# A change to a kernel

A Trainium2 kernel in raw Bass. Each change is traced through the code before it is run; then its result is given, and at the end why.

## The inputs

From the reference program:

~~~python
D_MODEL = 1024
BATCH = 1
SEQ = 256
DEPTH = 1
DEC_BATCH = 8
DEC_SEQ = 8
PAST_LEN = 2048
PAGE_SIZE = 128
GLA_HEADS = 4
GLA_DK = D_MODEL // 8
GLA_DV = D_MODEL // 4
GLA_KEY = GLA_HEADS * GLA_DK
GLA_VAL = GLA_HEADS * GLA_DV
GATE_RANK = 16
GATE_NORMALIZER = 16.0
GLA_CHUNK = 64
RMS_EPS = 1e-6
POOL_GROUPS = 4
POOL_WIDTH = D_MODEL // 2
POOL_GC = POOL_WIDTH // POOL_GROUPS
POOL_WINDOWS = (2, 4, 8, 16)
POOL_WMAX = 16
POOL_BUF = POOL_WMAX - 1
N_EXPERTS = 32
TOP_K = 4
D_FF = D_MODEL
SWIGLU_LIMIT = 7.0
GLU_ALPHA = 1.702
MOE_BLOCK = 128
LN_EPS = 1e-5
DEEPNORM_ALPHA = (2.0 * DEPTH) ** 0.25
DEEPNORM_BETA = (8.0 * DEPTH) ** -0.25
IN_SIZES = (GLA_KEY, GLA_KEY, GLA_VAL, GATE_RANK, GLA_VAL, POOL_WIDTH, D_MODEL, D_MODEL)
N_IN = sum(IN_SIZES)
kernel_name = 'gla_pool_gated_moe_deepnorm_step'
~~~

The reference program's inputs, by name, type and shape:

~~~text
x_prompt: float32 [1, 256, 1024]
x_sample: float32 [8, 8, 1024]
state_gla: float32 [1, 8, 4, 128, 256]
state_pool: float32 [1, 8, 15, 512]
w_in: float32 [1, 1024, 5648]
w_gk2: float32 [1, 16, 512]
b_gk: float32 [1, 512]
gla_norm_w: float32 [1, 256]
w_branch_gla: float32 [1, 1024, 1024]
w_pool_grp: float32 [1, 4, 128, 128]
pool_scale: float32 [1, 512]
w_branch_pool: float32 [1, 512, 1024]
b_gates: float32 [1, 2048]
w_out: float32 [1, 1024, 1024]
ln1_g: float32 [1, 1024]
ln1_b: float32 [1, 1024]
w_router: float32 [1, 1024, 32]
b_router: float32 [1, 32]
w_gu: float32 [1, 32, 1024, 2048]
b_gu: float32 [1, 32, 2048]
w_down: float32 [1, 32, 1024, 1024]
b_down: float32 [1, 32, 1024]
ln2_g: float32 [1, 1024]
ln2_b: float32 [1, 1024]
~~~

## The kernel

This version passes the check below. Parts that the changes do not touch are left out, as marked.

~~~python
from contextlib import ExitStack
import concourse.bass as bass
from concourse import mybir
D = 1024
KC = D // 128
NP, B, L = 256, 8, 8
NS = B * L
NT = NP + NS
HEADS, DK, DV = 4, 128, 256
C = 64
PBUF = 15
NE, TOPK = 32, 4
CAP = 64
PASSES = NT // CAP
RANKS = 24
# ... lines 16 to 18 left out
TILES = [(0, 128), (128, 128), (256, 64)]
# ... lines 20 to 25 left out
SLOTS = (MORE_AT + MORE) // 2
# ... lines 27 to 36 left out
UP_UNITS, DOWN_UNITS = KC // 2, KC // 4
EXP_UNITS = UP_UNITS + DOWN_UNITS
# ... lines 39 to 63 left out
UNIT_SEQ = {unit_at(n): n for n in range(NE * EXP_UNITS)}
PERIOD = 4
# ... lines 66 to 103 left out
BB = 7680
# ... lines 105 to 122 left out
ARENA = MISC + 64
Y = 0
RK = 3072
GW = 3552
# ... lines 127 to 149 stand in the diff
LOW0 = 17408
MORE_SLOTS = 18432
LN2 = MORE_SLOTS
def build(nc, x_p, x_s, state_gla, state_pool, w_gk2, w_grp,
# ... lines 154 to 160 left out
    ds = bass.ds
    with ExitStack() as ctx:
        def sem(name):
            return ctx.enter_context(nc.semaphore(name))
        f32r = mybir.dt.float32r
        with nc.sbuf_tensor("under_x", [128, G], f32), nc.sbuf_tensor("x_alone", [128, KC * NT], f32) as x_alone:
            pass
        with nc.sbuf_tensor("arena_r", [128, ARENA], f32r) as ar_r, \
                nc.sbuf_tensor("ring_r", [128, MORE_AT, UNIT], f32r) as ring_r:
            pass
        ar = ctx.enter_context(nc.sbuf_tensor("arena", [128, ARENA], f32))
# ... lines 172 to 174 left out
        n_later = ctx.enter_context(nc.sbuf_tensor("n_later", [1, 8], i32))
        ps = [ctx.enter_context(nc.psum_tensor(f"bank{i}", [128, 512], f32)) for i in range(8)]
        def reg(at, n, *dims, p=128, p0=0):
            v = ar[p0:p0 + p, at:at + n]
            if len(dims) == 1:
                v = v.rearrange("p (a b) -> p a b", a=dims[0])
            if len(dims) == 2:
                v = v.rearrange("p (a b c) -> p a b c", a=dims[0], b=dims[1])
            return v
        def cst(name, p=128, n=None):
            at, full = CST[name]
            return ar[0:p, CONST + at:CONST + at + (n or full)]
        ident = cst("ident")
        def reg_r(at, n, dim):
            return ar_r[:, at:at + n].rearrange("p (a b) -> p a b", a=dim)
# ... lines 190 to 198 left out
        bb = reg(BB, HEADS * NT, HEADS)
# ... lines 200 to 227 left out
        LATER_AT = SLOTS - EXP_UNITS
# ... lines 229 to 233 left out
        bdn_parts = ar_r[0:3 * NE, RES:RES + D]
        gw3 = reg(SG, 9 * NE, 3, 3)
        gwt = ar_r[0:3 * NE, GWT:GWT + NT]
        bgu = reg(BGU, 512, 16)
        cols = reg(COLS, 26)
        dec = reg(DEC, 48, HEADS)
        brt = reg(BR, NE)
        y = reg(Y, 3 * D, 3)
# ... lines 242 to 259 stand in the diff
        msk = reg(MSK, 3 * NE, 3)
        lg = reg(LG, 3 * NE, 3)
        mx = reg(MX, 8)
        oh = reg(RT, 3 * TOPK * NE, 3, TOPK)
        lists = ar[0:1, LISTS:LISTS + 2 * NID]
        found = ar[0:1, LISTS + 2 * NID:LISTS + 4 * NID]
# ... lines 266 to 319 left out
        merged = sem("merged")
# ... lines 321 to 344 left out
        act_step = sem("act_step")
        onehot_early = sem("onehot_early")
        onehot_ready = sem("onehot_ready")
# ... lines 348 to 353 stand in the diff
        res_high = sem("res_high")
        gathered = sem("gathered")
        xgt_ready = sem("xgt_ready")
        slots_turned = sem("slots_turned")
        slot_ready = sem("slot_ready")
# ... lines 359 to 365 left out
        act_ready = sem("act_ready")
        res_ready = sem("res_ready")
        pieces = sem("pieces")
        added = sem("added")
        blk = sem("blk_step")
        def full(name):
            n = NO[name]
            return bank_full[n % 8], n // 8 + 1
# ... lines 374 to 422 left out
        def landed_later(pos, b):
            s = POSITIONS[pos]
            return filled[s], b * 16 + 16 * (MIX_FILLS[s] + NE * EXP_UNITS // SLOTS + 1)
# ... lines 426 to 429 left out
        ex = [ps[(i + EX0) % 8] for i in range(8)]
        block = ctx.enter_context(nc.Block())
        @block.sync
        def _(sp):
# ... lines 434 to 449 left out
            def next_unit(n, m=None):
                was_up, e, j = unit_at(n - SLOTS)
                count = e * (UP_UNITS if was_up else DOWN_UNITS) + j + 1
                if m is not None:
                    count = m * (PERIOD * (UP_UNITS if was_up else DOWN_UNITS)) + count
                sp.wait_ge(up_used if was_up else down_used, count)
# ... lines 456 to 466 left out
            first = UNIT_SEQ[(True, 3, 0)]
# ... lines 468 to 476 left out
            count = sp.value_load(n_later[0:1, 0:1], min_val=0, max_val=RANKS)
            with sp.If(count > 0):
                with sp.Fori(0, count) as b:
                    e = sp.value_load(later[0:1, 1, ds(b, 1)], min_val=0, max_val=NE - 1)
                    sp.wait_ge(down_used, b * DOWN_UNITS + NE * DOWN_UNITS)
# ... lines 482 to 494 left out
        def _(pool):
# ... lines 496 to 523 left out
            for t, (t0, n) in enumerate(TILES):
                src = x_p[0, t0:t0 + n, :] if t < 2 else x_s.rearrange("b s d -> (b s) d")
                pool.dma_start(xr[0:n, t, :], src).then_inc(x_again, 16)
# ... lines 527 to 535 stand in the diff
            pool.dma_start(ln2[0], ln2_g[0:1, :].broadcast_to([128, D])).then_inc(ln2_in, 16)
            pool.dma_start(ln2[1], ln2_b[0:1, :].broadcast_to([128, D])).then_inc(ln2_in, 16)
            pool.wait_ge(stored, 16 * 2)
            pool.wait_ge(ln2_in, 32)
            for t in range(2):
                pool.wait_ge(y_scaled, t + 1)
                for half in range(2):
                    part = y[:, t, half * 512:(half + 1) * 512]
# ... lines 544 to 546 left out
        def _(pe):
            mm = nc.tensor.matmul
            def claim(name):
                n = NO[name]
                if n >= 8:
                    pe.wait_ge(bank_free[n % 8], n // 8)
                return ps[n % 8]
# ... lines 554 to 556 left out
            def weights_times(kind, i, rhs, chunks=KC, per_unit=2, between=None):
# ... lines 558 to 561 left out
                f0 = (i % per_unit) * 128
# ... lines 563 to 643 left out
            for h in range(HEADS):
                outs = [claim(("o", h, vc)) for vc in range(2)]
                pe.wait_ge(ss_in[h], 16)
                def old_states(vc):
                    def one(b):
                        s0 = NP + b * L
# ... lines 650 to 656 left out
                for half in range(2):
                    o = claim(("kv", h, half))
                    for c2 in range(2):
                        p0 = half * C
# ... lines 661 to 667 left out
                for vc in range(2):
                    o = outs[vc]
                    f0 = h * DV + vc * 128
# ... lines 671 to 715 left out
            for g in range(4):
                pe.wait_ge(po_ready, g + 2)
                o = claim(("grp", g))
                mm(o[:, 0:NT], wgrp[:, g, :], po[:, g, :], start=True, stop=True).then_inc(full(("grp", g))[0], 1)
# ... lines 720 to 724 left out
            def turn_h(t, h_count):
                n = TILES[t][1]
                for half in range(2):
                    pe.wait_ge(h_ready, h_count + half)
                    o = claim(("ht", t, half))
                    for c in range(4):
                        f0 = (4 * half + c) * 128
                        last = nc.tensor.transpose(o[:, c * n:(c + 1) * n], hrow[0:n, t, f0:f0 + 128], ident[0:n, 0:n])
                    last.then_inc(full(("ht", t, half))[0], 1)
            def router(t, ht_count):
# ... lines 735 to 739 left out
                last.then_inc(full(("lg", t))[0], 1)
            def ranks(t, mask_count):
# ... lines 742 to 744 left out
                for s in before:
                    n = TILES[s][1]
                    mm(o[:, 0:NE], cst("ones", p=n), msk[0:n, s, :], start=s == ORDER[0], stop=False)
                n = TILES[t][1]
                mm(o[:, 0:NE], cst("upto", p=n), msk[0:n, t, :], start=not before, stop=True)\
                    .then_inc(full(("rk", t))[0], 1)
            def released(i):
                n = (i + EX0) % 8
                pe.wait_ge(bank_free[n], LAST_USE[n])
# ... lines 754 to 765 stand in the diff
            samples_times("out", 1, ga)
            for j in range(4):
# ... lines 768 to 775 left out
            tokens_times("out", 2, 1, ga)
            ranks(0, 3)
# ... lines 778 to 813 stand in the diff
                    pos, landing = where(j)
                    pe.wait_ge(*landing)
                    w = slot_view(pos).rearrange("p (c n) -> p c n", c=2)
                    for c in range(2):
# ... lines 818 to 824 stand in the diff
                    if j % 2 and between:
                        between[j // 2]()
            def turn_up(idx):
                pe.wait_ge(hg_ready, idx + 1)
                for c in range(4):
                    nc.tensor.transpose(ex[2][:, c * 128:(c + 1) * 128], hg[:, c * 128:(c + 1) * 128], ident)
                pe.wait_ge(hu_ready, idx + 1)
                for c in range(4):
                    last = nc.tensor.transpose(ex[3][:, c * 128:(c + 1) * 128], hu[:, c * 128:(c + 1) * 128], ident)
                last.then_inc(turned, 1)
            def expert_down(idx, where, between=None):
                pe.wait_ge(act_ready, idx + 1)
                for j in range(DOWN_UNITS):
                    pos, landing = where(j)
                    pe.wait_ge(*landing)
                    w = slot_view(pos).rearrange("p (c n) -> p c n", c=4)
                    for c in range(4):
                        for side in range(2):
                            last = mm(ex[4][side * CAP:(side + 1) * CAP, :], actt[:, 4 * j + c, :],
                                      w[:, c, side * 512:(side + 1) * 512], start=j == 0 and c == 0,
                                      stop=j == DOWN_UNITS - 1 and c == 3)
                    last.then_inc(down_used, 1)
                    if j == 0 and between is not None:
                        between()
            def units(is_up, e, m=None):
                def where(j):
# ... lines 851 to 857 stand in the diff
                    t, half = i // 2, i % 2
                    t0 = (0, 128, NT - 128)[t]
# ... lines 860 to 888 stand in the diff
                first_gather(ORDER[2:], half, False).then_inc(gathered, 1)
            released(0)
            released(1)
            expert_up(units(True, 0), 0, gathers=1)
            pe.wait_ge(soft4_done, 1)
            o = claim(("gwt",))
            for t, (t0, n) in enumerate(TILES):
                last = nc.tensor.transpose(o[0:3 * NE, t0:t0 + n], gw3[0:n, t, :, :].rearrange("p a e -> p (a e)"), ident[0:n, 0:n])
            last.then_inc(full(("gwt",))[0], 1)
# ... lines 898 to 901 left out
            for t in range(3):
                t0 = (0, 128, NT - 128)[t]
                for i in range(2):
                    mm(ex[2 + 2 * t + i][:, :], gwt[:, t0:t0 + 128], bdn_parts[:, i * 512:(i + 1) * 512],
                       start=True, stop=True).then_inc(yb_full, 1)
# ... lines 907 to 933 stand in the diff
            steps = [0]
            def link(ins):
# ... lines 936 to 938 left out
            def high_part(n, half):
                act.wait_ge(filled[n % RING], 16 * (n // RING + 1))
                raw, hi, _ = parts(n)
                A(half_of(hi, half), half_of(raw, half), ACT.Copy).then_inc(high_ready, 1)
# ... lines 943 to 946 left out
            for i in range(4):
                act.wait_ge(x_in[i // 2], 16)
                A(xt[0][:, 2 * i:2 * i + 2, :], x_raw[:, 2 * i:2 * i + 2, :], ACT.Copy).then_inc(xt_high, 1)
# ... lines 950 to 952 left out
            A(wlr_parts[0].rearrange("p c (r n) -> p c r n", n=16), wlr.unsqueeze(2).broadcast_to([128, KC, 8, 16]),
              ACT.Copy).then_inc(wlr_high, 1)
            high_part(1, 0)
            high_part(1, 1)
            for i in range(4):
                act.wait_ge(*full(("k", i)))
                A(k[:, i, :], bank(("k", i))[:, 0:NT], ACT.Copy).then_inc(freed(("k", i)), 1)
                high_after(("k", i))
            act.wait_ge(*full(("lr",)))
            A(lrt, bank(("lr",))[0:16, 0:NT], ACT.Copy).then_inc(lr_ready, 1)
# ... lines 963 to 972 left out
            A(ee[:, :, :], ee[:, :, :], ACT.Ln, bias=1.0).then_inc(soft_ready, 1)
            act.wait_ge(xt_ready, KC // 2)
# ... lines 975 to 983 left out
            A(qe[:, :, :], bb[:, :, :], ACT.Exp, scale=1.0 / 16).then_inc(exp_ready, 1)
            A(ke[:, :, :], bb[:, :, :], ACT.Exp, scale=-1.0 / 16).then_inc(exp_ready, 1)
            A(eb[:, :, :], ee[:, :, :], ACT.Exp, scale=1.0 / 16).then_inc(exp_ready, 1)
            A(bl[:, :, :], bl[:, :, :], ACT.Exp, scale=1.0 / 16).then_inc(exp_ready, 1)
            for j in range(1, 4):
                keep_v(j)
            for t, (t0, n) in enumerate(TILES):
                act.wait_ge(*full(("kt", t)))
                A(klt[0:n, t, :], bank(("kt", t))[0:n, :], ACT.Copy).then_inc(klt_ready, 1)
# ... lines 993 to 998 left out
            for h in range(HEADS):
                for i in (2 * h, 2 * h + 1):
                    act.wait_ge(*full(("g", i)))
                    A(gs[:, i, :], bank(("g", i))[:, 0:NT], ACT.Sigmoid).then_inc(sig_ready, 1)
# ... lines 1003 to 1005 left out
                for vc in range(2):
                    act.wait_ge(*full(("o", h, vc)))
                    A(sq[:, vc, :], bank(("o", h, vc))[:, 0:NT], ACT.Square).then_inc(sq_ready, 1)
                    A(ot[:, 2 * h + vc, :], bank(("o", h, vc))[:, 0:NT], ACT.Copy).then_inc(freed(("o", h, vc)), 1)
# ... lines 1010 to 1022 left out
            for half in range(2):
                A(o_parts[0][:, 4 * half:4 * half + 4, :], ot[:, 4 * half:4 * half + 4, :], ACT.Copy).then_inc(o_high, 1)
# ... lines 1025 to 1036 left out
            for name, dst, n in ((("up",), pool_out_p, PBUF), (("us",), pool_out_s, NS)):
                act.wait_ge(*full(name))
                A(dst, bank(name)[0:n, :], ACT.Copy).then_inc(pool_out_ready, 1)
# ... lines 1040 to 1057 left out
            def turned_h(t):
                t0, n = TILES[t]
                for half in range(2):
                    act.wait_ge(*full(("ht", t, half)))
                    A(ot[:, 4 * half:4 * half + 4, t0:t0 + n],
                      bank(("ht", t, half))[:, 0:4 * n].rearrange("p (c n) -> p c n", n=n), ACT.Copy)\
                        .then_inc(ht_ready, 1)
            for i, t in enumerate(ORDER):
                n = TILES[t][1]
                act.wait_ge(var_ready, i + 1)
                A(rstd[0:n], mv[0:n, 1:2], ACT.Sqrt, bias=eps_ln[0:n]).then_inc(std_ready, 1)
                turned_h(t)
# ... lines 1070 to 1136 stand in the diff
                if t < 2:
                    act.wait_ge(y_centred, t + 1)
                    A(y[:, t, :], y[:, t, :], ACT.Copy, scale=rstd2[:, t:t + 1]).then_inc(y_scaled, 1)
        @block.vector
        def _(dve):
# ... lines 1142 to 1179 left out
            V.scalar_tensor_tensor(ee[:, :, :], bb[:, :, :], -1.0, bb[:, :, :], ALU.mult, ALU.max).then_inc(z_ready, 1)
# ... lines 1181 to 1330 left out
            for i in range(8):
                dve.wait_ge(*full(("bb", i)))
                ins = V.tensor_tensor(gb[:, i, :], gb[:, i, :], bank(("bb", i))[:, 0:NT], ALU.mult)
                ins.then_inc(freed(("bb", i)), 1)
                dve.wait_ge(freed(("bb", i)), NO[("bb", i)] // 8 + 1)
                V.tensor_tensor(ga[i], ga[i], gb[:, i, :], ALU.add).then_inc(merged, 1)
# ... lines 1337 to 1346 left out
            def centred(src, dst, n, count, gain, scale):
                dve.wait_ge(ln_step, normed[0])
                V.bn_aggr(mv[0:n], st6[0:n, :, :]).then_inc(var_ready, 1)
                dve.wait_ge(var_ready, count)
                link(V.scalar_tensor_tensor(dst, src, mv[0:n, 0:1], gain[0:n], ALU.subtract, ALU.mult))
                dve.wait_ge(std_ready, count)
                return V.reciprocal(scale, scale)
            def route(i, t):
                n = TILES[t][1]
                dve.wait_ge(*full(("lg", t)))
                link(V.tensor_tensor(lg[0:n, t, :], bank(("lg", t))[0:n, 0:NE], brt[0:n], ALU.add))
                link(V.max(mx[0:n], lg[0:n, t, :]))
                V.max_index(top_idx[0:n, :], mx[0:n], lg[0:n, t, :]).then_inc(freed(("lg", t)), 1)
                dve.wait_ge(freed(("lg", t)), NO[("lg", t)] // 8 + 1)
# ... lines 1361 to 1365 left out
                V.tensor_scalar(lg[0:n, t, 0:TOPK], mx[0:n, 0:TOPK], mx[0:n, 0:1], None, ALU.subtract)\
# ... lines 1367 to 1369 left out
            def first_onehot(t):
                n = TILES[t][1]
                dve.wait_ge(*full(("rk", t)))
                V.tensor_tensor(rank[:, t, 0:NE], bank(("rk", t))[:, 0:NE], msk[:, t, :], ALU.mult)\
# ... lines 1374 to 1381 stand in the diff
                dve.wait_ge(h_ready, 2 * i + 2)
                V.tensor_copy(h_parts[0][t][0:n, :], hrow[0:n, t, :]).then_inc(parts_step, 1)
                dve.wait_ge(parts_step, i + 1)
# ... lines 1385 to 1390 stand in the diff
                for side in range(2):
                    j = 2 * s + side
                    part = xr[0:NS, 2, j * 256:(j + 1) * 256]
                    last = V.scalar_tensor_tensor(part, part, ALPHA, bank(("outs", s))[side * NS:(side + 1) * NS, 0:256],
# ... lines 1395 to 1397 left out
                stats(xr[0:NS, 2, :], NS, s)
# ... lines 1399 to 1401 left out
            for t in range(2):
                for j in range(4):
                    dve.wait_ge(*full(("out", j, t)))
                    part = xr[:, t, j * 256:(j + 1) * 256]
# ... lines 1406 to 1412 left out
                    if j == 0:
                        V.memset(msk[NS:, 2, :], 0.0).then_inc(mask_ready, 1)
# ... lines 1415 to 1419 left out
                        first_onehot(0).then_inc(onehot_early, 1)
                link(centred(xr[:, t, :], hrow[:, t, :], 128, t + 2, ln1[0], rstd))
                scaled(hrow[:, t, :], 128, rstd, ln1[1], h_ready)
# ... lines 1423 to 1435 stand in the diff
            def gated(idx, e, base, actt_read=None):
                dve.wait_ge(turned, idx + 1)
                for i, dst in ((0, g1), (1, u1)):
                    bias = bgu[:, 8 * i:8 * i + 8, ds(e, 1)].rearrange("p (h c) a -> p h c a", h=2)
                    V.tensor_tensor(dst.rearrange("p (h c) s -> p h c s", h=2),
                                    ex[2 + i][:, :].rearrange("p (c h s) -> p h c s", h=2, s=CAP),
                                    bias.broadcast_to([128, 2, 4, CAP]), ALU.add).then_inc(blk, 1)
                dve.wait_ge(blk, base + 1)
                V.tensor_scalar(g1[:, :, :], g1[:, :, :], LIMIT, None, ALU.min).then_inc(gate_ready, 1)
                dve.wait_ge(blk, base + 2)
                V.tensor_scalar(u1[:, :, :], u1[:, :, :], LIMIT, -LIMIT, ALU.min, ALU.max).then_inc(blk, 1)
                dve.wait_ge(blk, base + 3)
                dve.wait_ge(gate_ready, idx + 1)
                V.scalar_tensor_tensor(u1[:, :, :], u1[:, :, :], 1.0, g1[:, :, :], ALU.add, ALU.mult).then_inc(blk, 1)
                dve.wait_ge(blk, base + 4)
                dve.wait_ge(swish_ready, idx + 1)
                if actt_read is not None:
                    dve.wait_ge(down_used, actt_read)
                V.tensor_tensor(actt[:, :, :], u1[:, :, :], sg[:, :, :], ALU.mult).then_inc(act_ready, 1)
            def add_pieces(pair, part):
                for i in range(3 * part, 3 * part + 3):
                    t, half = i // 2, i % 2
                    n = TILES[t][1]
# ... lines 1459 to 1491 stand in the diff
            dve.wait_ge(soft4_ready, 3)
            for t, (t0, n) in enumerate(TILES):
                last = V.reduce_sum(rsum[0:n, t:t + 1], sm[0:n, t, :], mybir.AxisListType.X)
            link(last)
            for t, (t0, n) in enumerate(TILES):
                last = V.reciprocal(rsum[0:n, t:t + 1], rsum[0:n, t:t + 1])
            link(last)
            for t, (t0, n) in enumerate(TILES):
                last = V.tensor_scalar(sm[0:n, t, :], sm[0:n, t, :], rsum[0:n, t:t + 1], None, ALU.mult)
            link(last)
            for t, (t0, n) in enumerate(TILES):
                last = V.tensor_tensor(oh[0:n, t, :, :], oh[0:n, t, :, :],
                                       sm[0:n, t, :].unsqueeze(2).broadcast_to([n, TOPK, NE]), ALU.mult)
            link(last)
            for t, (t0, n) in enumerate(TILES):
# ... lines 1507 to 1509 left out
            for t, (t0, n) in enumerate(TILES):
                last = V.tensor_copy(gw3[0:n, t, :, :], gw[0:n, t, :].unsqueeze(1).broadcast_to([n, 3, NE]))
            last.then_inc(soft4_done, 1)
            for t, (t0, n) in enumerate(TILES):
                last = V.tensor_copy(gw_parts[0][0:n, t, :], gw[0:n, t, :])
            last.then_inc(gw_step, 1)
            dve.wait_ge(gw_step, 1)
            for t, (t0, n) in enumerate(TILES):
                last = V.tensor_tensor(gw_parts[1][0:n, t, :], gw[0:n, t, :], gw_parts[0][0:n, t, :], ALU.subtract)
            last.then_inc(gw_step, 1)
# ... lines 1520 to 1524 left out
            cnt4 = bank(("cnt",))[0:1, 0:NE].unsqueeze(1).broadcast_to([1, PASSES - 1, NE])
# ... lines 1526 to 1540 left out
            dve.wait_ge(*full(("gwt",)))
            link(V.tensor_copy(gwt, bank(("gwt",))[0:3 * NE, 0:NT]))
            V.tensor_tensor(gwt[2 * NE:, :], bank(("gwt",))[2 * NE:3 * NE, 0:NT], gwt[2 * NE:, :], ALU.subtract)\
# ... lines 1544 to 1565 stand in the diff
                    b = dve.snap(loop)
# ... lines 1567 to 1576 stand in the diff
            dve.wait_ge(added, 6 * (NE // 2))
            for t, (t0, n) in enumerate(TILES):
# ... lines 1579 to 1589 left out
def laid_out(given):
# ... lines 1591 to 1597 left out
    units = []
# ... lines 1599 to 1632 left out
~~~

## The check

Each version is built for the chip and then run in the instruction-level simulator with its race detector on. The run must end, and the outputs must be finite and agree with the reference within bounds. A version can fail by a data race, a semaphore race, a deadlock, NaN or inf, wrong values, a read of memory that it has not written, or a refusal by the build. The simulator fills memory that was never written with NaN and refuses most reads of bytes that still belong to an earlier tile.

## Change 1, to the kernel above

~~~diff
--- before.py
+++ after.py
@@ -127,23 +127,21 @@
 MSK = 3648
 LG = 3744
 RES = 3840
-MX = 4864
-RT = 4872
-LISTS = 5256
+OH = 4864
+IDR = 5632
 XGT = 5816
-ACTT = 6840
-SLOT_T = 7352
-WS = 7672
-G1 = 7680
-U1 = 8192
+G1 = 7864
+SLOT_T = 8376
+WS = 8696
 LOW1 = 8704
 SG = 9728
 HIGH_H = VR
 LOW2 = KLT
-OH = 14336
-IDR = 14720
-HG = 14848
-HU = 15360
+MX = 14336
+RT = 14344
+ACTT = 14848
+LISTS = ACTT
+U1 = 15360
 BDR = 15872
 GWT = 16896
 GWR = 17216
@@ -242,18 +240,18 @@
         hrow = y
         h_parts = ([ar_r[:, HIGH_H + t * D:HIGH_H + (t + 1) * D] for t in range(3)],
                    [ar_r[:, at:at + D] for at in (LOW0, LOW1, LOW2)])
-        xgt = reg(XGT, 1024, KC)
-        onehot = reg_r(OH, 3 * 128, 3)
+        xgt = reg(XGT, 2048, KC)
+        onehot = ar_r[:, OH:OH + 768].rearrange("p (a t s) -> p a t s", a=2, t=3)
         ident_r = ar_r[:, IDR:IDR + 128]
         actt = reg(ACTT, 512, KC)
         g1 = reg(G1, 512, KC)
         u1 = reg(U1, 512, KC)
         sg = reg(SG, 512, KC)
-        hg = reg(HG, 512)
-        hu = reg(HU, 512)
+        hg = reg(G1, 512)
+        hu = reg(U1, 512)
         res_parts = (ar_r[:, RES:RES + D], ar_r[:, BDR:BDR + D])
-        slot_t = ar_r[:, SLOT_T:SLOT_T + NT]
-        slot_w = reg(WS, 1)
+        slot_t = (ar_r[:, SLOT_T:SLOT_T + NT], ar_r[:, GWT:GWT + NT])
+        slot_w = reg(WS, 2)
         rank = reg(RK, 3 * PASSES * NE, 3)
         gw = reg(GW, 3 * NE, 3)
         gw_parts = [reg_r(GWR + 96 * i, 3 * NE, 3) for i in range(2)]
@@ -348,6 +346,7 @@
         parts_step = sem("parts_step")
         parts_ready = sem("parts_ready")
         ident_ready = sem("ident_ready")
+        rows_zero = sem("rows_zero")
         bdn_high = sem("bdn_high")
         bdn_ready = sem("bdn_ready")
         gw_step = sem("gw_step")
@@ -527,9 +526,8 @@
             pool.wait_ge(*full(("grp", 3)))
             pool.dma_start(ln1[0], ln1_g[0:1, :].broadcast_to([128, D])).then_inc(ln1_in, 16)
             pool.dma_start(ln1[1], ln1_b[0:1, :].broadcast_to([128, D])).then_inc(ln1_in, 16)
-            pool.wait_ge(*full(("bb", 7)))
+            pool.wait_ge(*full(("lg", 1)))
             pool.dma_start(lists, c_lists).then_inc(late_in, 16)
-            pool.wait_ge(*full(("lg", 1)))
             for i in range(3):
                 pool.dma_start(bdn_rows[i * NE:(i + 1) * NE, :], b_down[0, :, :]).then_inc(bdn_in, 16)
             pool.wait_ge(up_used, LN2_FREE)
@@ -754,12 +752,14 @@
             def first_gather(tiles, half, first):
                 for c in range(4 * half, 4 * half + 4):
                     for t in tiles:
-                        n = TILES[t][1]
                         for a in range(2):
-                            last = mm(ex[6 + half][:, (c % 4) * 128:(c % 4 + 1) * 128], h_parts[a][t][0:n, c * 128:(c + 1) * 128],
-                                      onehot[0:n, t, :], start=first and t == tiles[0] and a == 0 and c % 4 == 0,
+                            last = mm(ex[6 + half][:, (c % 4) * 128:(c % 4 + 1) * 128], h_parts[a][t][:, c * 128:(c + 1) * 128],
+                                      onehot[:, 0, t, :], start=first and t == tiles[0] and a == 0 and c % 4 == 0,
                                       stop=not first and a == 1, skip_group_check=True)
                 return last
+            def keep_clock(n):
+                for _ in range(n):
+                    mm(spare[:, :], h_parts[0][0][:, 0:128], h_parts[0][0][:, 0:512], start=True, stop=True)
             for j in range(4):
                 pe.wait_ge(*unit_landed("out", j))
             samples_times("out", 0, ga, counted=merged)
@@ -778,36 +778,49 @@
             tokens_times("out", 3, 1, ga)
             released(6)
             released(7)
+            pe.wait_ge(rows_zero, 1)
             pe.wait_ge(onehot_early, 1)
             pe.wait_ge(parts_ready, 2)
             for half in range(2):
                 first_gather(ORDER[:2], half, True)
+            spare = claim(("gwt",))
+            keep_clock(2)
             turn_h(1, 5)
+            keep_clock(2)
             router(1, 6)
+            keep_clock(6)
             ranks(1, 4)
             o = claim(("cnt",))
             for t, (t0, n) in enumerate(TILES):
                 last = mm(o[0:1, 0:NE], cst("ones", p=n, n=1), msk[0:n, t, :], start=t == 0, stop=t == 2)
             last.then_inc(full(("cnt",))[0], 1)
-            def gather(pair_count):
-                pe.wait_ge(onehot_ready, pair_count)
+            keep_clock(2)
+            def gather_pair(pair):
                 for c in range(KC):
-                    for t, (t0, n) in enumerate(TILES):
+                    for t in range(3):
                         for a in range(2):
                             last = mm(ex[6 + c // 4][:, (c % 4) * 128:(c % 4 + 1) * 128],
-                                      h_parts[a][t][0:n, c * 128:(c + 1) * 128], onehot[0:n, t, :],
+                                      h_parts[a][t][:, c * 128:(c + 1) * 128], onehot[:, pair, t, :],
                                       start=t == 0 and a == 0, stop=t == 2 and a == 1)
                     if c % 4 == 3:
                         last.then_inc(gathered, 1)
-            def turn_slots():
+            def gather_four(half):
+                for c in range(4):
+                    f0 = (4 * half + c) * 128
+                    for t in range(3):
+                        for a in range(2):
+                            last = mm(ex[6 + c // 2][:, (c % 2) * 256:(c % 2 + 1) * 256], h_parts[a][t][:, f0:f0 + 128],
+                                      onehot[:, :, t, :], start=t == 0 and a == 0, stop=t == 2 and a == 1)
+                last.then_inc(gathered, 1)
+            def turn_slots(pair):
                 for t, (t0, n) in enumerate(TILES):
-                    mm(ex[5][:, t0:t0 + n], onehot[0:n, t, :], ident_r[0:n, 0:n], start=True, stop=True)
-                for t, (t0, n) in enumerate(TILES):
+                    mm(ex[5][:, t0:t0 + n], onehot[:, pair, t, :], ident_r[:, 0:n], start=True, stop=True)
+                for t in range(3):
                     for a in range(2):
-                        last = mm(ex[5][:, NT:NT + NE], onehot[0:n, t, :], gw_parts[a][0:n, t, :],
+                        last = mm(ex[5][:, NT:NT + NE], onehot[:, pair, t, :], gw_parts[a][:, t, :],
                                   start=t == 0 and a == 0, stop=t == 2 and a == 1)
                 last.then_inc(slots_turned, 1)
-            def expert_up(where, half, gathers=None, between=()):
+            def expert_up(where, block, gathers=None, between=()):
                 for j in range(UP_UNITS):
                     if gathers is not None and j % 2 == 0:
                         pe.wait_ge(xgt_ready, 2 * gathers - 1 + j // 2)
@@ -818,7 +831,7 @@
                         for i in range(2):
                             for side in range(2):
                                 last = mm(ex[i][side * CAP:(side + 1) * CAP, :],
-                                          xgt[:, 2 * j + c, half * CAP:(half + 1) * CAP],
+                                          xgt[:, 2 * j + c, block * CAP:(block + 1) * CAP],
                                           w[:, c, i * D + side * 512:i * D + (side + 1) * 512],
                                           start=j == 0 and c == 0, stop=j == UP_UNITS - 1 and c == 1)
                     last.then_inc(up_used, 1)
@@ -851,7 +864,7 @@
                     n = UNIT_SEQ[(is_up, e, j)]
                     return n % SLOTS, landed(n, m)
                 return where
-            def scatter(pair, blocks, part):
+            def scatter(pair, of_quad, blocks, part):
                 pe.wait_ge(res_ready, blocks)
                 pe.wait_ge(slot_ready, pair + 1)
                 for i in range(3 * part, 3 * part + 3):
@@ -860,29 +873,50 @@
                     if i >= 3:
                         pe.wait_ge(added, pair * 6 + i - 2)
                     for a in range(2):
-                        last = mm(ex[5 + i % 3][:, :], slot_t[:, t0:t0 + 128], res_parts[a][:, half * 512:(half + 1) * 512],
-                                  start=a == 0, stop=a == 1)
+                        last = mm(ex[5 + i % 3][:, :], slot_t[of_quad][:, t0:t0 + 128],
+                                  res_parts[a][:, half * 512:(half + 1) * 512], start=a == 0, stop=a == 1)
                     last.then_inc(pieces, 1)
-            def pair_of_blocks(p, m=None, first=False, last=False):
-                pair = p if m is None else m * 2 + p
-                e = 2 * p if m is None else m * 4 + 2 * p
+            def first_pair(q, m=None, first=False):
+                quad = q if m is None else m + q
+                e = 4 * quad
                 turn_up(e)
-                expert_up(units(True, 2 * p + 1, m), 1,
-                          between=() if first else [lambda: scatter(pair - 1, e, 0), lambda: scatter(pair - 1, e, 1)])
+                expert_up(units(True, 4 * q + 1, m), 1,
+                          between=() if first else [lambda: scatter(2 * quad - 1, 1, e, 0), lambda: scatter(2 * quad - 1, 1, e, 1)])
+                if first:
+                    pe.wait_ge(onehot_ready, 2)
+                else:
+                    pe.wait_ge(added, 12 * quad - 2)
+                expert_down(e, units(False, 4 * q, m), between=lambda: turn_slots(0))
+                if first:
+                    gather_pair(1)
+                turn_up(e + 1)
+                expert_up(units(True, 4 * q + 2, m), 2, gathers=2 if first else None)
+                pe.wait_ge(res_ready, e + 1)
+                pe.wait_ge(slot_ready, 2 * quad + 1)
+                expert_down(e + 1, units(False, 4 * q + 1, m), between=lambda: turn_slots(1))
+            def second_pair(q, m=None, last=False):
+                quad = q if m is None else m + q
+                e = 4 * quad + 2
+                turn_up(e)
+                pe.wait_ge(slot_ready, 2 * quad + 2)
+                expert_up(units(True, 4 * q + 3, m), 3,
+                          between=[lambda: scatter(2 * quad, 0, e, 0), lambda: scatter(2 * quad, 0, e, 1)])
+                def gather_first():
+                    pe.wait_ge(onehot_ready, quad + 3)
+                    pe.wait_ge(added, 12 * quad + 6)
+                    gather_four(0)
                 if last:
                     pe.wait_ge(act_ready, e + 1)
                     turn_up(e + 1)
-                if not first:
-                    pe.wait_ge(added, pair * 6 - 2)
-                expert_down(e, units(False, 2 * p, m), between=turn_slots)
-                if not last:
-                    if not first:
-                        pe.wait_ge(added, pair * 6)
-                    gather(pair + 2)
+                    expert_down(e, units(False, 4 * q + 2, m))
+                else:
+                    expert_down(e, units(False, 4 * q + 2, m), between=gather_first)
+                    pe.wait_ge(xgt_ready, 2 * quad + 5)
+                    gather_four(1)
                     turn_up(e + 1)
-                    expert_up(units(True, 2 * p + 2, m), 0, gathers=pair + 2)
+                    expert_up(units(True, 4 * q + 4, m), 0, gathers=quad + 3)
                 pe.wait_ge(res_ready, e + 1)
-                expert_down(e + 1, units(False, 2 * p + 1, m))
+                expert_down(e + 1, units(False, 4 * q + 3, m))
             pe.wait_ge(onehot_ready, 1)
             pe.wait_ge(parts_ready, 3)
             for half in range(2):
@@ -907,27 +941,30 @@
             pe.wait_ge(yb_used, 6)
             pe.wait_ge(ident_ready, 1)
             pe.wait_ge(gw_step, 2)
-            pair_of_blocks(0, first=True)
-            with pe.Fori(0, NE // PERIOD - 1) as loop:
+            first_pair(0, first=True)
+            second_pair(0)
+            with pe.Fori(0, NE // PERIOD - 2) as loop:
                 m = pe.snap(loop)
-                pair_of_blocks(1, m)
-                pair_of_blocks(2, m)
-            pair_of_blocks(NE // 2 - 1, last=True)
-            scatter(NE // 2 - 1, NE, 0)
-            scatter(NE // 2 - 1, NE, 1)
+                first_pair(1, m)
+                second_pair(1, m)
+            first_pair(NE // PERIOD - 1)
+            second_pair(NE // PERIOD - 1, last=True)
+            scatter(NE // 2 - 1, 1, NE, 0)
+            scatter(NE // 2 - 1, 1, NE, 1)
             pe.wait_ge(lists_ready, 1)
             count = pe.value_load(n_later[0:1, 0:1], min_val=0, max_val=RANKS)
             with pe.If(count > 0):
                 with pe.Fori(0, count) as loop:
                     b = pe.snap(loop)
                     pe.wait_ge(added, b * 6 + 6 * (NE // 2))
-                    gather(b + NE // 2 + 1)
-                    turn_slots()
-                    expert_up(lambda j: (LATER_AT + j, landed_later(LATER_AT + j, b)), 0, gathers=b + NE // 2 + 1)
+                    pe.wait_ge(onehot_ready, b + NE // 4 + 2)
+                    gather_pair(0)
+                    turn_slots(0)
+                    expert_up(lambda j: (LATER_AT + j, landed_later(LATER_AT + j, b)), 0, gathers=b + NE // 4 + 2)
                     turn_up(b + NE)
                     expert_down(b + NE, lambda j: (LATER_AT + UP_UNITS + j, landed_later(LATER_AT + UP_UNITS + j, b)))
-                    scatter(b + NE // 2, b + NE + 1, 0)
-                    scatter(b + NE // 2, b + NE + 1, 1)
+                    scatter(b + NE // 2, 0, b + NE + 1, 0)
+                    scatter(b + NE // 2, 0, b + NE + 1, 1)
         @block.scalar
         def _(act):
             A = nc.scalar.activation
@@ -1070,67 +1107,87 @@
                 act.wait_ge(ht_ready, 2 * i + 2)
                 for half in range(2):
                     act.sem_inc(freed(("ht", t, half)), 1)
-            def keep_gathered(count):
+            def keep_pair(pair, count):
+                s0 = pair * 128
                 for half in range(2):
                     act.wait_ge(gathered, 2 * count - 1 + half)
-                    A(xgt[:, 4 * half:4 * half + 4, :], ex[6 + half][:, :].rearrange("p (c s) -> p c s", s=128), ACT.Copy)\
-                        .then_inc(xgt_ready, 1)
-            def keep_slots(count, experts):
+                    A(xgt[:, 4 * half:4 * half + 4, s0:s0 + 128], ex[6 + half][:, :].rearrange("p (c s) -> p c s", s=128),
+                      ACT.Copy).then_inc(xgt_ready, 1)
+            def keep_four(half, count):
+                act.wait_ge(gathered, 2 * count - 1 + half)
+                for i in range(2):
+                    c0 = 4 * half + 2 * i
+                    last = A(xgt[:, c0:c0 + 2, :], ex[6 + i][:, :].rearrange("p (c s) -> p c s", s=256), ACT.Copy)
+                last.then_inc(xgt_ready, 1)
+            def keep_slots(pair, count, experts):
                 act.wait_ge(slots_turned, count)
                 for half, e in enumerate(experts):
                     p0 = half * CAP
-                    A(slot_w[p0:p0 + CAP, :], ex[5][p0:p0 + CAP, ds(NT + e, 1)], ACT.Copy)
-                A(slot_t, ex[5][:, 0:NT], ACT.Copy).then_inc(slot_ready, 1)
+                    A(slot_w[p0:p0 + CAP, pair:pair + 1], ex[5][p0:p0 + CAP, ds(NT + e, 1)], ACT.Copy)
+                A(slot_t[pair], ex[5][:, 0:NT], ACT.Copy).then_inc(slot_ready, 1)
             def keep_gate(idx):
+                if not (isinstance(idx, int) and idx == 0):
+                    act.wait_ge(act_ready, idx)
                 act.wait_ge(up_used, (idx + 1) * UP_UNITS)
                 A(hg, ex[0][:, :], ACT.Copy).then_inc(hg_ready, 1)
             def swish(idx):
                 act.wait_ge(gate_ready, idx + 1)
                 A(sg[:, :, :], g1[:, :, :], ACT.Sigmoid, scale=GLU_ALPHA).then_inc(swish_ready, 1)
-            def keep_output(idx, half, count):
+            def keep_output(idx, pair, half, count):
                 act.wait_ge(slot_ready, count)
                 act.wait_ge(down_used, (idx + 1) * DOWN_UNITS)
                 p0 = half * CAP
                 for side in range(2):
                     last = A(res_parts[0][p0:p0 + CAP, side * 512:(side + 1) * 512],
-                             ex[4][side * CAP:(side + 1) * CAP, :], ACT.Copy, scale=slot_w[p0:p0 + CAP, 0:1])
+                             ex[4][side * CAP:(side + 1) * CAP, :], ACT.Copy, scale=slot_w[p0:p0 + CAP, pair:pair + 1])
                 last.then_inc(res_high, 1)
-            def pair_of_blocks(pair, last=False):
-                e = pair * 2
+            def quad_of_blocks(quad, first=False, last=False):
+                e = quad * 4
                 swish(e)
                 keep_gate(e + 1)
+                keep_slots(0, quad * 2 + 1, (e, e + 1))
+                keep_output(e, 0, 0, quad * 2 + 1)
+                if first:
+                    keep_pair(1, 2)
+                swish(e + 1)
+                keep_gate(e + 2)
+                keep_slots(1, quad * 2 + 2, (e + 2, e + 3))
+                keep_output(e + 1, 0, 1, quad * 2 + 1)
+                swish(e + 2)
+                keep_gate(e + 3)
                 if last:
-                    swish(e + 1)
-                keep_slots(pair + 1, (e, e + 1))
-                keep_output(e, 0, pair + 1)
-                if not last:
-                    keep_gathered(pair + 2)
-                    swish(e + 1)
-                    keep_gate(e + 2)
-                keep_output(e + 1, 1, pair + 1)
+                    swish(e + 3)
+                    keep_output(e + 2, 1, 0, quad * 2 + 2)
+                else:
+                    keep_four(0, quad + 3)
+                    keep_output(e + 2, 1, 0, quad * 2 + 2)
+                    keep_four(1, quad + 3)
+                    swish(e + 3)
+                    keep_gate(e + 4)
+                keep_output(e + 3, 1, 1, quad * 2 + 2)
             for i, t in enumerate(ORDER):
                 n = TILES[t][1]
                 act.wait_ge(max_ready, i + 1)
                 A(sm[0:n, t, :], lg[0:n, t, 0:4], ACT.Exp).then_inc(soft4_ready, 1)
-            keep_gathered(1)
+            keep_pair(0, 1)
             act.wait_ge(bdn_in, 48)
             A(bdn_parts, bdn_rows, ACT.Copy).then_inc(bdn_high, 1)
             keep_gate(0)
-            pair_of_blocks(0)
-            with act.Fori(1, NE // 2 - 1) as pair:
-                pair_of_blocks(act.snap(pair))
-            pair_of_blocks(NE // 2 - 1, last=True)
+            quad_of_blocks(0, first=True)
+            with act.Fori(1, NE // 4 - 1) as quad:
+                quad_of_blocks(act.snap(quad))
+            quad_of_blocks(NE // 4 - 1, last=True)
             act.wait_ge(lists_ready, 1)
             count = act.value_load(n_later[0:1, 0:1], min_val=0, max_val=RANKS)
             with act.If(count > 0):
                 with act.Fori(0, count) as loop:
                     b = act.snap(loop)
                     e = act.value_load(later[0:1, 1, ds(b, 1)], min_val=0, max_val=NE - 1)
-                    keep_gathered(b + NE // 2 + 1)
-                    keep_slots(b + NE // 2 + 1, (e,))
+                    keep_pair(0, b + NE // 4 + 2)
+                    keep_slots(0, b + NE // 2 + 1, (e,))
                     keep_gate(b + NE)
                     swish(b + NE)
-                    keep_output(b + NE, 0, b + NE // 2 + 1)
+                    keep_output(b + NE, 0, 0, b + NE // 2 + 1)
             for t, (t0, n) in enumerate(TILES):
                 act.wait_ge(var_ready, t + 4)
                 A(rstd2[0:n, t:t + 1], mv[0:n, 1:2], ACT.Sqrt, bias=eps_ln[0:n]).then_inc(std_ready, 1)
@@ -1374,8 +1431,8 @@
                     .then_inc(freed(("rk", t)), 1)
                 dve.wait_ge(freed(("rk", t)), NO[("rk", t)] // 8 + 1)
                 for e in range(2):
-                    last = V.tensor_scalar(onehot[0:n, t, e * CAP:(e + 1) * CAP], cst("iota64", p=n),
-                                           rank[0:n, t, e:e + 1], None, ALU.is_equal)
+                    last = V.tensor_scalar(onehot[:, 0, t, e * CAP:(e + 1) * CAP], cst("iota64"),
+                                           rank[:, t, e:e + 1], None, ALU.is_equal)
                 return last
             def split_h(i, t):
                 n = TILES[t][1]
@@ -1385,6 +1442,11 @@
                 V.tensor_tensor(h_parts[1][t][0:n, :], hrow[0:n, t, :], h_parts[0][t][0:n, :], ALU.subtract)\
                     .then_inc(parts_ready, 1)
             V.tensor_copy(ident_r, ident).then_inc(ident_ready, 1)
+            for part in h_parts:
+                V.memset(part[2][NS:, :].bitcast(f32), 0.0)
+            for part in gw_parts:
+                last = V.memset(part[NS:, 2, :].bitcast(f32), 0.0)
+            last.then_inc(rows_zero, 1)
             dve.wait_ge(ln1_in, 32)
             for s in range(2):
                 dve.wait_ge(*full(("outs", s)))
@@ -1423,13 +1485,13 @@
                 split_h(t + 1, t)
             route(2, 1)
             first_onehot(1).then_inc(onehot_ready, 1)
-            def make_onehot(col, blocks=2):
-                for t, (t0, n) in enumerate(TILES):
-                    last = V.tensor_tensor(onehot[0:n, t, 0:blocks * CAP].rearrange("p (h s) -> p h s", h=blocks),
-                                           cst("iota64", p=n).unsqueeze(1).broadcast_to([n, blocks, CAP]),
-                                           rank[0:n, t, ds(col, blocks)].unsqueeze(2).broadcast_to([n, blocks, CAP]),
-                                           ALU.is_equal)
-                return last
+            def make_onehot(col, pair):
+                out = onehot[:, pair, :, :].rearrange("p t (h s) -> p t h s", h=2)
+                return V.tensor_tensor(out, cst("iota64").unsqueeze(1).unsqueeze(1).broadcast_to([128, 3, 2, CAP]),
+                                       rank[:, :, ds(col, 2)].unsqueeze(3).broadcast_to([128, 3, 2, CAP]), ALU.is_equal)
+            def make_later(col):
+                return V.tensor_tensor(onehot[:, 0, :, 0:CAP], cst("iota64").unsqueeze(1).broadcast_to([128, 3, CAP]),
+                                       rank[:, :, ds(col, 1)].broadcast_to([128, 3, CAP]), ALU.is_equal)
             def keep_up(idx):
                 dve.wait_ge(up_used, (idx + 1) * UP_UNITS)
                 V.tensor_copy(hu, ex[1][:, :]).then_inc(hu_ready, 1)
@@ -1459,33 +1521,43 @@
                     dve.wait_ge(pieces, pair * 6 + i + 1)
                     piece = y[0:n, t, half * 512:(half + 1) * 512]
                     V.tensor_tensor(piece, piece, ex[5 + i % 3][128 - n:, :], ALU.add).then_inc(added, 1)
-            def low_output(idx, half):
+            def low_output(idx, pair, half):
                 dve.wait_ge(res_high, idx + 1)
                 p0 = half * CAP
                 for side in range(2):
                     f0 = side * 512
                     last = V.scalar_tensor_tensor(res_parts[1][p0:p0 + CAP, f0:f0 + 512], ex[4][side * CAP:(side + 1) * CAP, :],
-                                                  slot_w[p0:p0 + CAP, 0:1], res_parts[0][p0:p0 + CAP, f0:f0 + 512],
+                                                  slot_w[p0:p0 + CAP, pair:pair + 1], res_parts[0][p0:p0 + CAP, f0:f0 + 512],
                                                   ALU.mult, ALU.subtract)
                 last.then_inc(res_ready, 1)
-            def pair_of_blocks(pair, first=False, last=False):
-                e = pair * 2
+            def quad_of_blocks(quad, first=False, last=False):
+                e = quad * 4
                 gated(e, e, e * 4)
                 if not first:
-                    add_pieces(pair - 1, 0)
+                    add_pieces(quad * 2 - 1, 0)
                 keep_up(e + 1)
                 if not first:
-                    add_pieces(pair - 1, 1)
+                    add_pieces(quad * 2 - 1, 1)
+                low_output(e, 0, 0)
+                gated(e + 1, e + 1, e * 4 + 4)
+                keep_up(e + 2)
+                low_output(e + 1, 0, 1)
+                gated(e + 2, e + 2, e * 4 + 8)
                 if not last:
-                    dve.wait_ge(slots_turned, pair + 1)
-                    make_onehot(e + 2).then_inc(onehot_ready, 1)
-                    low_output(e, 0)
-                gated(e + 1, e + 1, e * 4 + 4, actt_read=(e + 1) * DOWN_UNITS if last else None)
+                    dve.wait_ge(slots_turned, quad * 2 + 2)
+                    make_onehot(e + 4, 0)
+                    make_onehot(e + 6, 1).then_inc(onehot_ready, 1)
+                add_pieces(quad * 2, 0)
+                keep_up(e + 3)
+                add_pieces(quad * 2, 1)
+                if not last:
+                    low_output(e + 2, 1, 0)
+                gated(e + 3, e + 3, e * 4 + 12, actt_read=(e + 3) * DOWN_UNITS if last else None)
                 if last:
-                    low_output(e, 0)
+                    low_output(e + 2, 1, 0)
                 else:
-                    keep_up(e + 2)
-                low_output(e + 1, 1)
+                    keep_up(e + 4)
+                low_output(e + 3, 1, 1)
             for p in range(1, PASSES):
                 last = V.tensor_scalar(rank[:, :, p * NE:(p + 1) * NE], rank[:, :, 0:NE], -float(CAP * p), None, ALU.add)
             link(last)
@@ -1544,22 +1616,23 @@
                 .then_inc(gwt_ready, 1)
             dve.wait_ge(gwt_ready, 1)
             dve.sem_inc(freed(("gwt",)), 1)
+            make_onehot(2, 1).then_inc(onehot_ready, 1)
             keep_up(0)
             for t, (t0, n) in enumerate(TILES):
                 for i in range(2):
                     dve.wait_ge(yb_full, 2 * t + i + 1)
                     V.scalar_tensor_tensor(y[0:n, t, i * 512:(i + 1) * 512], hrow[0:n, t, i * 512:(i + 1) * 512], ALPHA,
                                            ex[2 + 2 * t + i][128 - n:, :], ALU.mult, ALU.add).then_inc(yb_used, 1)
-            pair_of_blocks(0, first=True)
-            with dve.Fori(1, NE // 2 - 1) as pair:
-                pair_of_blocks(dve.snap(pair))
-            pair_of_blocks(NE // 2 - 1, last=True)
+            quad_of_blocks(0, first=True)
+            with dve.Fori(1, NE // 4 - 1) as quad:
+                quad_of_blocks(dve.snap(quad))
+            quad_of_blocks(NE // 4 - 1, last=True)
             add_pieces(NE // 2 - 1, 0)
             add_pieces(NE // 2 - 1, 1)
             count = dve.value_load(n_later[0:1, 0:1], min_val=0, max_val=RANKS)
             with dve.If(count > 0):
                 dve.wait_ge(slots_turned, NE // 2)
-                V.memset(onehot[:, :, CAP:].bitcast(f32), 0.0)
+                V.memset(onehot[:, 0, :, CAP:].bitcast(f32), 0.0)
                 for part in res_parts:
                     V.memset(part[CAP:, :].bitcast(f32), 0.0)
                 with dve.Fori(0, count) as loop:
@@ -1567,10 +1640,10 @@
                     col = dve.value_load(later[0:1, 0, ds(b, 1)], min_val=0, max_val=NE * PASSES - 1)
                     e = dve.value_load(later[0:1, 1, ds(b, 1)], min_val=0, max_val=NE - 1)
                     dve.wait_ge(slots_turned, b + NE // 2)
-                    make_onehot(col, 1).then_inc(onehot_ready, 1)
+                    make_later(col).then_inc(onehot_ready, 1)
                     keep_up(b + NE)
                     gated(b + NE, e, b * 4 + NE * 4)
-                    low_output(b + NE, 0)
+                    low_output(b + NE, 0, 0)
                     add_pieces(b + NE // 2, 0)
                     add_pieces(b + NE // 2, 1)
             dve.wait_ge(ln2_in, 32)
~~~

### Trace

1. Inventory, in diff order.
 - Layout: OH 4864 (768 wide), IDR 5632, XGT 5816 (2048), G1 7864, SLOT_T 8376, WS 8696, MX 14336, RT 14344, ACTT = LISTS = 14848, U1 15360. `hg` and `hu` become G1 and U1, and `slot_t[1]` is GWT.
 - New semaphore `rows_zero`. The `lists` DMA moves behind `full(("lg", 1))`.
 - PE: K=128 gathers, `keep_clock`, `gather_pair`, `gather_four`, `turn_slots(pair)`, `scatter(..., of_quad, ...)`, and quads of four experts in a 6-trip loop.
 - ACT: `keep_pair`, `keep_four`, two `slot_w` columns, an `act_ready` wait in `keep_gate`, quads.
 - DVE: full-partition one-hots, zeroed rows, `make_onehot(col, pair)`, `make_later`, quads.

2. Regions. RES 3840–4864, OH to 5632, IDR to 5760, XGT 5816–7864, G1 to 8376, SLOT_T to 8696, WS to 8698, LOW1 8704. High side: RT ends 14728, ACTT to 15360, U1 to 15872, BDR to 16896, GWT to 17216, GWR to 17408. These do not intersect except by design. `cnt4` has (PASSES-1)*NE = 128 entries. If that is NID, `lists` and `found` take 512 words and end at 15360. The line defining NID is left out.

3. Does `lists` still live when `gated` writes `actt`? The list computation stands in left-out DVE lines before quad 0. SP and ACT use `later` and `n_later`, and PE uses `n_later`. `n_later` is its own tensor, while the definition of `later` is left out. DVE reads `n_later` without a `lists_ready` wait there, which fits DVE as its producer. No printed line shows a late reader of LISTS.

4. Why the DMA moved: the last router must finish with memory at 14848 first. The wait on `full(("lg", 1))` comes after the PE router in tile order, so the bytes are past that reader.

5. Are the new K=128 rows defined? `h_parts` tile 2 rows 64–127 and `gw_parts` tile 2 rows are memset, and PE waits `rows_zero` before `first_gather`. `rank[:, t, 0:NE]` is bank times `msk[:, t, :]` on all partitions, with `msk[NS:, 2, :]` zeroed. GWR could lie inside the `ot` span that `turned_h` rewrites (the OT constant is left out). In that case the zeros become finite transposed values, multiplied by zero one-hot rows, provided that `iota64` excludes rank 0. The existing use of masked rank for unchosen tokens requires that exclusion. As arithmetic the product stays zero, which does not settle whether the simulator refuses the read.

6. `keep_clock` writes the `gwt` bank. `claim(("gwt",))` waits for the prior use to be freed. Could it be ex[6], which holds open gather sums? `released(6)` and `released(7)` wait for LAST_USE before `gwt` is consumed, so a `gwt` bank there would already hang the passing version. Later transposes overwrite and only the second claim increments `full`. Its operands `h_parts[0][0]` are covered by `parts_ready` 2.

7. Alias hg/g1. ACT `keep_gate(1)` waits `act_ready` 1, after DVE's last g1 read and ACT's swish(0). DVE writes g1 in `gated(1)` after `turned` 2, when PE has read hg. For hu/u1, DVE writes `hu` in `keep_up(1)` right after `gated(0)` read u1. This is write-after-read on one strict FIFO engine. The Trainium skill warns of stale reads after writes, and u1's own write was waited through `blk`. PE's old read of hu finished before `turned`.

8. One-hot counts. `first_onehot(1)` gives 1, `make_onehot(2, 1)` gives 2, quad 0 gives 3, quad 6 gives 9. PE waits 1, 2, then `quad + 3` = 3..9, then later b=0 waits 0+8+2 = 10. These match. Overwriting follows `slots_turned` 2*quad+2, behind both turns and, in quad 0, `gather_pair(1)`.

9. Gather counts. `gathered` is 2 after the first, 4 after `gather_pair(1)`, and 5, 6 in quad 0. `keep_four(half, 3)` waits 5 and 6. PE waits `xgt_ready` 5 before `gather_four(1)` reuses the banks. `expert_up(..., gathers=3)` waits 5 and 6. Quad 6 reaches 18, and later b=0 waits 19. Chunk map: ex[6] holds chunks 0,1 and ex[7] holds 2,3 at 256 columns, matching `c0 = 4*half + 2*i`. Each output is 256 columns, within one bank. Each accumulation group ends before the next `start` in its bank.

10. Banks 5–7. `turn_slots(0)` in quad q waits `added` 12q-2: pieces of pair 2q-1 up to i=3 give 12q-6+4. `turn_slots(1)` waits `slot_ready` 2q+1, and the pair-2q scatter waits 2q+2. Banks 6 and 7 for that scatter need pieces 4,5 of pair 2q-1. `res_ready` 4q+2 follows `add_pieces(2q-1, 1)` on DVE. `gather_four(0)` waits `added` 12q+6, all of pair 2q. The next scatter follows `xgt_ready` 2q+6.

11. Bank 4 and residual rows. down(e) follows `res_ready` e inside the scatter, down(e+1) waits `res_ready` e+1, down(e+2) follows scatter's `res_ready` e+2, down(e+3) waits e+3. Result rows are rewritten only after the PE scatters that precede the corresponding down.

12. `slot_t[1]` over GWT: the last gwt matmul is before `yb_used` 6, and ACT writes only after `slots_turned` 2. Column 0 of `slot_w` is rewritten after the next turn, behind `added`. Column 1 is behind the scatter's `res_ready`.

13. Progress, quad 0. PE: turn 0, up 1, down 0 with slots 0, gather pair 1, turn 1, up 2, down 1 with slots 1, turn 2, up 3 with scatter, down 2 with gather. ACT: swish 0, gate 1, slots 0, output 0, pair 1, swish 1, gate 2, slots 1, output 1, swish 2, gate 3, four(0). DVE: gated 0, up 1, low 0, gated 1, up 2, low 1, gated 2, one-hots, pieces. Each waited item precedes its waiter, with no cycle.

14. Middle and last. Trip m=2 has quad 3; units 5..8 plus m*4 give experts 13..16. Consumption order up, down, up, down is unchanged, so unit filling keeps its order. Loop 6 trips plus quads 0 and 7 make 8. In quad 7, turn 31 precedes down 30. `actt_read` = 31*DOWN_UNITS protects actt, and `keep_gate(31)` waits `act_ready` 31. The `landed` formula is left out; the same unit numbers arise as before.

15. Operands: `make_onehot` uses three free dimensions, as `gated` already does. `gather_four` streams a two-dimensional 256-column moving operand. The later path writes only pair 0, zeroes its upper columns after `slots_turned` 16, and scatters with slot_t[0] after `slot_ready` b+17.

16. Weighing: no printed line gives a fault. The riskiest new access is ACT writing `hg` over g1, closed by `act.wait_ge(act_ready, idx)`. Residual doubt rests on hidden aliases of moved regions and on the same-engine hu/u1 reuse. The forecast is a pass.

Verdict before the run: it passes the check (chance of passing: 77 in 100).

### Result

The version failed with a data race.

~~~text
RaceCondition: Single-core race (core 0)
WRITE(arena_r) without proper synchronization with prior op READ(arena) which is DVE instruction #241, but this WRITE is only synchronized with DVE instructions through #240.
Prior Instruction I-5326 : DVE TensorTensor wait:S[bank5_free]>=15 out=[dt.float32@arena_set+9536:[[28056, 128], [1, 320]]] in=[dt.float32@arena_set+9536:[[28056, 128], [1, 320]], dt.float32@arena_set+17088:[[28056, 128], [1, 320]]] op=AluOpType.add  update:S[merged]++1
Current Instruction I-5331 : DVE Memset out=[dt.float32@arena_r_set+1812864:[[28056, 64], [1, 32]]] mode=Const constant=0 
~~~

## Trying a fix

The prior read is the `merged` addition on DVE: its second input, 17088 to 17408, is likely `gb[:, 7, :]`. The memset's 1812864 is 64 * 28056 + 17280, and 17280 is GWR + 64: rows from NS of `gw_parts[0][:, 2, :]`. The change put this memset before any DVE wait that covers the addition, and queue order is not enough. It must move behind a wait. Directly before the `gw_parts` copies is best: the passing version already overwrote these columns there, and a later `turned_h` cannot spoil the zeros. `rows_zero` then guards `h_parts` alone; `gw_step` 2 covers the rest. The same slip stands in `keep_up`, whose `hu` overwrites `u1` while `gated`'s last read is unwaited: `up_used` does not imply `act_ready`.

~~~diff
--- before.py
+++ after.py
@@ -1444,7 +1444,5 @@
             V.tensor_copy(ident_r, ident).then_inc(ident_ready, 1)
             for part in h_parts:
-                V.memset(part[2][NS:, :].bitcast(f32), 0.0)
-            for part in gw_parts:
-                last = V.memset(part[NS:, 2, :].bitcast(f32), 0.0)
+                last = V.memset(part[2][NS:, :].bitcast(f32), 0.0)
             last.then_inc(rows_zero, 1)
             dve.wait_ge(ln1_in, 32)
@@ -1494,4 +1492,6 @@
                                        rank[:, :, ds(col, 1)].broadcast_to([128, 3, CAP]), ALU.is_equal)
             def keep_up(idx):
+                if not (isinstance(idx, int) and idx == 0):
+                    dve.wait_ge(act_ready, idx)
                 dve.wait_ge(up_used, (idx + 1) * UP_UNITS)
                 V.tensor_copy(hu, ex[1][:, :]).then_inc(hu_ready, 1)
@@ -1583,4 +1583,6 @@
                 last = V.tensor_copy(gw3[0:n, t, :, :], gw[0:n, t, :].unsqueeze(1).broadcast_to([n, 3, NE]))
             last.then_inc(soft4_done, 1)
+            for part in gw_parts:
+                V.memset(part[NS:, 2, :].bitcast(f32), 0.0)
             for t, (t0, n) in enumerate(TILES):
                 last = V.tensor_copy(gw_parts[0][0:n, t, :], gw[0:n, t, :])
~~~

The moved memsets stand where the same columns were already written safely, and PE reads them only after `gw_step` 2. Each `keep_up(idx)` follows `gated(idx - 1)` in DVE order, so the `act_ready` wait is met without a cycle, in the loops and the later path too. The risk is a second fault: the run stopped before the quads, and the moved OH, XGT, LISTS and SLOT_T regions rest partly on left-out lines. Chance of passing: 66 in 100.

The patched version passed the check.

The run confirms that the two patches together pass, though the patched version was not run on a chip. It cures the reported pair with no wait added there, giving up only the early place of the gw memsets. The `keep_up` wait was not tested alone; the code supports it. That `turned_h` could spoil the zeros is a guess at a left-out line. The columns already written there were so in rows below NS only.

## Why change 1 failed

The rule comes from the message: here the DVE write over bytes that an earlier DVE instruction reads needed a wait or an explicit drain between them that covers the read, directly or through another engine, and queue order does not count for this check. Before the change no memset stood between `ident_r` and the `ln1_in` wait, and `gw_parts` was first written on DVE at the copies before `gw_step`, after waits such as `full(("lg", 1))`.

On a chip the case is unclear. The Trainium skill calls VectorE strict FIFO and measures a stale read after a write on one engine; that measurement is of the other order of accesses.

The trace in hindsight. Step 5 asked only whether the zeroed rows are defined and what might rewrite them later. It never asked who last used the GWR bytes before the memset. The columns of `gb` are left out, so this exact pair could not be confirmed beforehand. The printed `merged` loop shows no DVE wait for the eighth increment, but lines 1337 to 1346 are left out, so the code alone did not settle that such a wait was missing.

Step 7 had a pair of the same kind in print and closed it falsely: "This is write-after-read on one strict FIFO engine." The earlier kernel kept HU at 15360 and U1 at 8192, so `hu` and `u1` shared no bytes. The patched version adds `dve.wait_ge(act_ready, idx)` to `keep_up`. Step 16's "no printed line gives a fault" falls with it. The message does not report this pair, and no run stopped on it. Had step 7 asked for a semaphore, the forecast would have been a data race.

To carry over. When a change adds or re-aliases a DVE write, find the last DVE read of those bytes and a wait or an explicit drain between them that covers that read, directly or through another engine. For this race detector do not count on DVE's FIFO order to close a write after a read.
